# A change to a kernel

A Trainium2 kernel in raw Bass. Each change is traced through the code before it is run; then its result is given, and at the end why.

## The inputs

From the reference program:

~~~python
D_MODEL = 1024
BATCH = 1
SEQ = 256
DEPTH = 2
N_HEADS = 8
N_KV_HEADS = 2
HEAD_DIM = 64
ATTN_WIDTH = N_HEADS * HEAD_DIM
KV_WIDTH = N_KV_HEADS * HEAD_DIM
WINDOW = 128
ROT_DIM = HEAD_DIM // 4
ROPE_THETA = 500000.0
HGRN_HEADS = 4
HGRN_HEAD_DIM = 128
HGRN_WIDTH = HGRN_HEADS * HGRN_HEAD_DIM
CHUNK = 64
NORM_EPS = 1e-6
MASK_VALUE = -1e30
SPLITS = (ATTN_WIDTH, KV_WIDTH, KV_WIDTH, ATTN_WIDTH,
          HGRN_WIDTH, HGRN_WIDTH, HGRN_WIDTH, HGRN_WIDTH,
          D_MODEL, D_MODEL)
IN_WIDTH = 2 * ATTN_WIDTH + 2 * KV_WIDTH + 4 * HGRN_WIDTH + 2 * D_MODEL
DEPTH_2 = 1
N_ATT_HEADS = 8
ATT_WIDTH = N_ATT_HEADS * HEAD_DIM
Q_BLOCK = 128
CONV_WIDTH = 512
CONV_K = 3
N_GROUPS = 4
EXPERTS_PER_GROUP = 4
N_EXPERTS = N_GROUPS * EXPERTS_PER_GROUP
TOP_K_IN_GROUP = 2
D_EXPERT = 256
PLE_DIM = 256
EPS = 1e-6
NEG_INF = -1e30
PROJ_SIZES = (ATT_WIDTH, ATT_WIDTH, ATT_WIDTH, N_ATT_HEADS,
              CONV_WIDTH, CONV_WIDTH, CONV_WIDTH, D_MODEL, D_MODEL)
def setup_inputs(seed=0):
    out = dict(first_inputs(seed))
    for name, value in second_inputs(seed + 1).items():
        if name != "x":
            out[name + "_2"] = value
    return out
def setup_inputs(seed=0):
    import zlib
    import numpy as np
    out = dict(_drawn_inputs(seed))
    spreads = {}
    factors = {'attn_sinks': 8.0,
     'lb_logits': 6.515,
     'q_norm_g_2': 3.968,
     'k_norm_g_2': 4.785,
     'b_rg_2': 3.176,
     'b_re_2': 21.435,
     'ple_norm_g_2': 6.364}
    for name, (base, spread) in spreads.items():
        noise = np.random.default_rng([zlib.crc32(name.encode()), seed]).standard_normal(out[name].shape)
        drawn = base * np.exp(spread * noise) if base else spread * noise
        out[name] = __import__('jax').numpy.asarray(drawn.astype(out[name].dtype))
    for name, factor in factors.items():
        out[name] = (out[name] * factor).astype(out[name].dtype)
    return out
~~~

## The kernel

This version passes the check below. Parts that the changes do not touch are left out, as marked.

~~~python
from contextlib import ExitStack
import numpy as np
import concourse.bass as bass
from concourse import mybir
F32 = mybir.dt.float32
F32R = mybir.dt.float32r
I32 = mybir.dt.int32
U8 = mybir.dt.uint8
ALU = mybir.AluOpType
ACT = mybir.ActivationFunctionType
AX = mybir.AxisListType.X
P = 128
TT = 2
D = 1024
HEAD = 64
KT = D // P
W = 512
RING = 3
# ... lines 19 to 45 left out
STEPS = 16
def step_tiles():
    out = []
    for s in range(STEPS):
        out += [("up0", s), ("up1", s)]
        if s >= 2:
            out.append(("down", s - 2))
    return out + [("down", STEPS - 2), ("down", STEPS - 1)]
EXPERT_TILES = step_tiles()
# ... lines 55 to 60 stand in the diff
    return t - RING if t < TM + RING else None if t == TM + RING else t - RING - 1
def loads_of(t):
    return sum(slot(u) == slot(t) for u in range(t + 1))
# ... lines 64 to 105 left out
def build(nc, A, out):
    ctx = ExitStack()
    with ctx:
# ... lines 109 to 144 left out
        ident = sb("ident", [P, P])
# ... lines 146 to 156 left out
        ones = sb("ones", [P, P])
# ... lines 158 to 161 left out
        hst = sb("hst", [P, 32])
# ... lines 163 to 171 left out
        one = sb("one", [P, 4])
# ... lines 173 to 215 left out
        tri = sc128[:, 0:256]
# ... lines 217 to 224 left out
        pl, pg = pl_t, pg_t
# ... lines 226 to 245 left out
        ghot, unequal = part(790, TT, 4), part(800, 4)
        shifted, exps_ = part(450, 40), part(490, 40)
        sq_a, sq_b, is_at = part(534, 4, 4), part(550, 4, 4), part(566, 4, 4)
        by_size, minus_at, order, before = part(582, 4), part(586, 4), part(590, 4), part(594, 4)
        at_group, pairs = part(804, 4, 4), part(820, 4, 2)
        slot_of_g, slot_of, share = part(598, TT, 4), part(606, TT), part(608, TT, 4)
        full, full2, four, at_hot = part(616, TT, 4, 4), part(648, TT, 4, 4), part(680, TT, 4), part(688, TT, 4)
        weights, slots = part(696, TT, 17), part(730, 2, 17)
        slot_id, group_id = part(764, 2), part(766, 4)
# ... lines 255 to 260 stand in the diff
        aux_ready = [sem(f"aux_ready{i}") for i in range(2)]
        aux_free = [sem(f"aux_free{i}") for i in range(2)]
        in_norm_w, in_rows, in_pos, in_sinks, in_small, in_fw, in_p = (
            sem(n) for n in ("in_norm_w", "in_rows", "in_pos", "in_sinks", "in_small", "in_fw", "in_p"))
        in_x = [sem(f"in_x{h}") for h in range(2)]
        x_ready, std_ready = sem("x_ready"), sem("std_ready")
        hT_hi_ready, hT_lo_ready = sem("hT_hi_ready"), sem("hT_lo_ready")
        names = ("ident_ready", "iota_ready", "amask_ready", "cols_ready", "setup_pe", "lb_in", "lb_exp",
# ... lines 269 to 271 left out
                 "qk_ready", "v_ready", "qT_ready", "kT_ready", "S_ready", "p_ready", "sinkexp_in",
                 "sinkexp_ready", "pT_ready", "z_ready", "g_ready", "gate_in", "gate_ready", "osq_ready", "oss_ready",
                 "ostd_ready", "b_ready", "bT_hi_ready", "bT_lo_ready", "a_ready", "aT_hi_ready", "aT_lo_ready",
# ... lines 275 to 285 stand in the diff
        def tile_width(tile):
            return tile[2] * tile[4]
        rows = [("norm_w", A["norm_w"].rearrange("l (k c) -> (l k) c", c=P)),
# ... lines 289 to 296 left out
        def load_rows(engine, some, loaded):
            for name, src in some:
                a = COL_AT[name]
                dst = colrows[a:a + COL_COUNT[name], :]
                if src.shape[1] < P:
                    dst = dst.rearrange("r (two c) -> r two c", two=2)
                    src = src.unsqueeze(1).broadcast_to([1, 2, HEAD])
                engine.dma_start(dst, src).then_inc(loaded, 16)
        def load_x(engine, h):
            c = slice(h * W, (h + 1) * W)
# ... lines 307 to 310 left out
        def _(sp):
            def load(t, halves, sofar):
                sp.wait_ge(lo_split, sofar + 1)
                sp.sem_inc(S["load_begun"], 1)
                (dst, src), second = halves
                if t % NT1 == 0:
                    sp.dma_start(dst, src).then_inc(S["half_loaded"], 16)
                    sp.sem_inc(raw_loaded[slot(t)], 16)
                else:
                    sp.dma_start(dst, src).then_inc(raw_loaded[slot(t)], 16)
                sp.dma_start(*second).then_inc(raw_loaded[slot(t)], 16)
            def halves(t, tile, layer=None):
                matrix, k0, nk, col, width = tile
                w = A[matrix] if layer is None else A[matrix][layer]
                src = w[k0 * P:(k0 + nk) * P, col:col + width].rearrange("(k p) n -> p k n", p=P)
                dst = raws[slot(t)][:, 0:nk * width].rearrange("p (k n) -> p k n", n=width)
                return [(dst[:, 0:nk // 2], src[:, 0:nk // 2]), (dst[:, nk // 2:nk], src[:, nk // 2:nk])]
            def load_late(t, halves_):
                if slot_before(t) is not None:
                    sp.wait_ge(lo_split, RING + slot_before(t) + 1)
                else:
                    sp.wait_ge(S["router_ready"], 1)
                for dst, src in halves_:
                    sp.dma_start(dst, src).then_inc(raw_loaded[slot(t)], 16)
            def expert_halves(t, e, part):
                if part == "down":
                    src = A["w_down_2"][e].rearrange("(p k) n -> p (k n)", k=2)
# ... lines 338 to 349 left out
            for h in range(2):
                sp.dma_start(f_bias[64 * h:64 * h + 8, :], A["b_f_2"].unsqueeze(1)).then_inc(S["f_bias_in"], 16)
            for a, n, src in ((8, 4, A["b_rg_2"]), (12, 16, A["b_re_2"])):
                sp.dma_start(bias[:, a:a + n], src.partition_broadcast(P)).then_inc(in_small, 16)
            sp.dma_start(wf[:], A["w_in_2"][:, 1536:1544].rearrange("(k p) n -> p k n", p=P)).then_inc(in_small, 16)
            sp.dma_start(wr[:, :, 0:4], A["w_rg_2"].rearrange("(k p) n -> p k n", p=P)).then_inc(in_small, 16)
            sp.dma_start(wr[:, :, 4:20], A["w_re_2"].rearrange("(k p) n -> p k n", p=P)).then_inc(in_small, 16)
            for i in range(NT2):
                load(T2 + i, halves(T2 + i, B2_TILES[i]), T2 + i)
                if i == 0:
                    sp.wait_ge(hT_lo_ready, 4 * KT)
                    sp.dma_start(fw, A["final_norm_w"].partition_broadcast(P)).then_inc(in_fw, 16)
                if i == 1:
                    sp.wait_ge(S["b_ready"], 2)
                    sp.dma_start(p_tok, A["p_2"].rearrange("(t p) n -> p t n", p=P)).then_inc(in_p, 16)
            src = A["w_ple_2"].rearrange("(k p) n -> p k n", p=P)
            dst = raws[slot(TM)].rearrange("p (k n) -> p k n", n=D)
            load_late(TM, [(dst[:, k], src[:, k]) for k in range(2)])
            sp.wait_ge(S["order_ready"], 1)
            first = []
            for key in EXPERT_TILES:
                kind, s = key
                t = AT_TILE[key]
                if kind == "up0" and s < 4:
                    first.append(sp.value_load(order_i[:, s:s + 1], min_val=0, max_val=3))
                part = {"up0": 0, "up1": 1, "down": "down"}[kind]
# ... lines 376 to 396 stand in the diff
            def step(ins):
                angle_count[0] += 1
                ins.then_inc(S["angle_chain"], 1)
                pool.wait_ge(S["angle_chain"], angle_count[0])
            def rope_angles():
# ... lines 402 to 408 left out
                step(pool.tensor_scalar(rope_t[:, 1], rope_t[:, 1], 12582912.0, None, ALU.add))
# ... lines 410 to 416 left out
                step(pool.tensor_scalar(rope_t[:, 4], rope_t[:, 0], np.pi / 2, None, ALU.add))
# ... lines 418 to 422 left out
            pool.memset(ident[:], 0.0).then_inc(S["pool_chain"], 1)
# ... lines 424 to 444 left out
            pool.dma_start(ffn_gain[:], A["ffn_norm_g_2"].rearrange("(p k) -> p k", k=KT)).then_inc(S["ffn_gain_in"], 16)
# ... lines 446 to 450 left out
            pool.memset(tri, 1.0).then_inc(S["pool_chain"], 1)
# ... lines 452 to 456 left out
            pool.affine_select(out=sel3, in_=sel3, compare_op=ALU.not_equal, fill=-1.0, base=-64,
                               pattern=[[-1, 8], [0, P]], channel_multiplier=1).then_inc(S["selneg_ready"], 1)
            pool.affine_select(out=tri[:, 0:P], in_=tri[:, 0:P], compare_op=ALU.is_ge, fill=0.0, base=0,
                               pattern=[[1, P]], channel_multiplier=-1).then_inc(S["tri_ready"], 1)
# ... lines 461 to 467 left out
            pool.tensor_tensor(pairs, at_group[:, :, 0:2], at_group[:, :, 2:4], ALU.add).then_inc(S["order_chain"], 1)
            pool.wait_ge(S["order_chain"], 2)
            pool.tensor_tensor(order, pairs[:, :, 0], pairs[:, :, 1], ALU.add).then_inc(S["order_chain"], 1)
            pool.wait_ge(S["order_chain"], 3)
            pool.tensor_copy(order_i, order[0:1, :]).then_inc(S["order_ready"], 1)
        @block.tensor
        def _(pe):
# ... lines 475 to 478 left out
            def products(dst, lhs, k, tt, rhs, start, stop):
                a_hi = lhs[0][:, k, tt * P:(tt + 1) * P]
                a_lo = lhs[1][:, k, tt * P:(tt + 1) * P]
                pe.matmul(dst, a_hi, rhs[0], start=start, stop=False, skip_group_check=True)
                pe.matmul(dst, a_hi, rhs[1], start=False, stop=False, skip_group_check=True)
                return pe.matmul(dst, a_lo, rhs[0], start=False, stop=stop, skip_group_check=True)
            def tile_parts(t, n, width=2048):
                return [w[slot(t)][:, 0:width].rearrange("p (k n) -> p k n", n=n) for w in (his, los)]
            def use_tile(t, sofar, body, n, width=2048, first_half=None):
                if first_half is None:
                    pe.wait_ge(lo_split, sofar + (RING + 1))
                body(tile_parts(t, n, width)).then_inc(tile_done, 1)
            def products_T(dst, w, k, c, acts, start, stop):
                cs = slice(c * P, (c + 1) * P)
# ... lines 493 to 495 left out
            def first_products(dst, w, acts, acts_wait, first_half):
                pe.wait_ge(S["half_hi"], first_half)
                for k in range(2):
                    acts_wait(k)
                    for c in range(4):
                        cs = slice(c * P, (c + 1) * P)
# ... lines 502 to 509 left out
            def group_T(tiles, first, sofar, acts, turn, acts_wait=None, between=None, mid=None, first_half=None):
                pair, value = turn
                pe.wait_ge(mm_free[pair], value)
                for j in range(len(tiles)):
                    def body(parts):
# ... lines 515 to 533 left out
            def group(tiles, first, sofar, lhs, turn, lhs_wait=None, between=None, mid=None, in_aux=False, first_half=None):
# ... lines 535 to 537 left out
                for j, tile in enumerate(tiles):
# ... lines 539 to 541 left out
                    def body(parts):
# ... lines 543 to 565 left out
            def transposes(turn, blocks):
                ps = begin(turn)
# ... lines 568 to 574 left out
            def spread_r(turn, n):
                pe.wait_ge(S["diag_ready"], n)
                ps = begin(turn)
# ... lines 578 to 580 left out
            hT, aT, bT = (hT_hi, hT_lo), (aT_hi, aT_lo), (bT_hi, bT_lo)
# ... lines 582 to 585 left out
            def score_unit(turn, u, qpart, kpart, bias2):
                ps = begin(turn)
# ... lines 588 to 600 left out
            def pv(turn, u, n, vpart):
                pe.wait_ge(S["pT_ready"], n * 3 + (u + 1))
                ps = begin(turn)
# ... lines 604 to 624 left out
            with pe.Fori(0, 2) as L:
                def job(name):
                    return AUX1.turn(name, L)
                def level(j):
                    name = f"L{j}"
                    pe.wait_ge(S["W_ready"], level_count(j, L))
                    ps = begin(job(name))
# ... lines 632 to 642 left out
                def hgrn_out():
# ... lines 644 to 646 left out
                    ps = begin(job("OH"))
# ... lines 648 to 721 left out
            def forget_logits():
                pe.wait_ge(S["wf_lo_ready"], 1)
                ps = begin(job("FL"))[:, 0:256]
# ... lines 725 to 735 left out
            def scores2(u):
                if u == 0:
# ... lines 738 to 740 left out
                    pe.wait_ge(S["selneg_ready"], 1)
# ... lines 742 to 780 left out
            for i, name in enumerate(("o0", "o1")):
                group(B2_TILES[t:t + 2], T2 + t, T2 + t, hT, MM2.turn(name), hT_part(5) if i == 0 else None,
# ... lines 783 to 785 left out
            def router(half):
                pe.wait_ge(S["xT_ready"], 4 * half + 4)
                if half == 0:
                    pe.wait_ge(in_small, 16 * 5)
                for tt in range(TT):
                    for k in range(4 * half, 4 * half + 4):
                        last = pe.matmul(logits_at[:, tt * W:tt * W + 20], xT[:, k, tt * P:(tt + 1) * P], wr[:, k, :],
                                         start=k == 0, stop=k == KT - 1, skip_group_check=True)
                if half == 1:
                    last.then_inc(S["router_ready"], 1)
# ... lines 796 to 806 stand in the diff
                for tt in range(TT):
                    last = products(mm[c][:, tt * W:(tt + 1) * W], aT, 2 + k, tt,
                                    [q[:, k, c * W:(c + 1) * W] for q in tile_parts(TM, D)], k == 0, k == 1)
# ... lines 810 to 819 left out
            ple(1, 1).then_inc(tile_done, 1)
            pe.wait_ge(S["pick_ready"], 2)
            pe.wait_ge(S["x_hi_ready"], 2)
            pe.wait_ge(S["x_lo_ready"], 2)
            for h in range(2):
                pe.wait_ge(S["ple_taken"], h + 1)
                for i, (x_part, tt) in enumerate(((x_hi, 0), (x_hi, 1), (x_lo, 0), (x_lo, 1))):
# ... lines 827 to 832 left out
            def slot_products():
                pe.wait_ge(S["slot_diag_ready"], 1)
# ... lines 835 to 846 left out
            def up(s, part):
# ... lines 848 to 856 left out
                for k in range(4):
                    if s == 0:
                        pe.wait_ge(hT_lo_ready, 6 * KT + 4 * part + k + 1)
                        if k < 3:
                            pe.wait_ge(S["quarter_lo"], 3 * part + k + 1)
# ... lines 862 to 865 left out
                    for w in WINDOWS[s % 4]:
# ... lines 867 to 870 left out
                        last = pe.matmul(dst, a_lo, q[0][:, k], start=False, stop=part == 1 and k == 3,
                                         skip_group_check=True)
                last.then_inc(tile_done, 1)
# ... lines 874 to 882 left out
            def down(s):
# ... lines 884 to 886 left out
                parts = tile_parts(t, D)
# ... lines 888 to 894 left out
                last.then_inc(tile_done, 1)
            for s in range(STEPS):
# ... lines 897 to 900 left out
                if s >= 2:
                    down(s - 2)
            hidden_T(STEPS - 1)
            down(STEPS - 2)
            down(STEPS - 1)
            for w in range(2):
                for c in range(2):
                    bank = aux[0] if c == 0 else mm[0]
# ... lines 909 to 912 left out
                    for tt in range(TT):
                        for i, y in enumerate((y_hi[w], y_lo[w])):
                            last = pe.matmul(bank[:, tt * W:(tt + 1) * W], pick_T[:, w, tt * P:(tt + 1) * P],
                                             y[:, c * W:(c + 1) * W], start=w == 0 and i == 0, stop=w == 1 and i == 1,
                                             skip_group_check=True)
# ... lines 918 to 927 stand in the diff
                for j in range(2):
                    t = TG + 2 * c + j
                    def body(parts):
                        for k in range(4):
                            if c == 0:
                                pe.wait_ge(hT_lo_ready, 7 * KT + 4 * j + k + 1)
                            for tt in range(TT):
                                last = products(bank[:, tt * W:(tt + 1) * W], hT, 4 * j + k, tt, [q[:, k, :] for q in parts],
# ... lines 936 to 949 stand in the diff
            load_rows(act, rows[:1], in_norm_w)
            act.wait_ge(S["consts_ready"], 1)
            act.activation(hst[:, 31:32], one[:, 1:2], ACT.Copy)
            chain = [0]
            def link(ins):
                chain[0] += 1
                ins.then_inc(S["act_chain"], 1)
                act.wait_ge(S["act_chain"], chain[0])
            def release(ins, free, value, event):
                ins.then_inc(free, 1)
                act.wait_ge(free, value + 1)
                act.sem_inc(event, 1)
            def hi(t, width, sofar, loads):
                act.wait_ge(raw_loaded[slot(t)], loads)
                act.wait_ge(tile_done, sofar + 1)
                act.activation(w_hi[:, slot(t), 0:width], raw[:, slot(t), 0:width], ACT.Copy).then_inc(hi_split, 1)
            def hi_in_halves(t, sofar, loads, n):
                act.wait_ge(S["half_loaded"], n * 16 + 16)
                act.wait_ge(tile_done, sofar + 1)
                act.activation(w_hi[:, slot(t), 0:1024], raw[:, slot(t), 0:1024], ACT.Copy).then_inc(S["half_hi"], 1)
                act.wait_ge(raw_loaded[slot(t)], loads)
                act.activation(w_hi[:, slot(t), 1024:2048], raw[:, slot(t), 1024:2048], ACT.Copy).then_inc(hi_split, 1)
            def squares(h, halves):
                if halves is not None:
                    act.wait_ge(x_ready, halves)
                for tt in range(TT):
                    ins = act.activation(E[0][:, tt * W:(tt + 1) * W], x[:, tt, h * W:(h + 1) * W], ACT.Square,
                                         accum_out=st[:, 2 * h + tt:2 * h + tt + 1])
                link(ins)
                if h == 0:
                    link(act.activation(st[:, 4:6], st[:, 0:2], ACT.Identity, bias=one[:, 0:1], scale=1.0 / D))
            def root():
                for tt in range(TT):
                    ins = act.activation(st[:, 6 + tt:7 + tt], st[:, 2 + tt:3 + tt], ACT.Sqrt, bias=st[:, 4 + tt:5 + tt],
                                         scale=1.0 / D)
                ins.then_inc(std_ready, 1)
            def split_T(turn, h, gains, use):
                pair, value = turn
                act.wait_ge(aux_ready[pair], value)
                for k in range(4):
                    act.activation(hT_hi[:, 4 * h + k, :], aux[pair][:, k * 256:(k + 1) * 256], ACT.Copy,
                                   scale=gains[:, 4 * h + k:4 * h + k + 1]).then_inc(hT_hi_ready, 1)
            def exps(u, n, n_heads):
                act.wait_ge(S["S_ready"], n * 3 + (u + 1))
                w = 1024 // n_heads
                for i in range(n_heads):
                    src = s_ring[:, u % 2, i * w:(i + 1) * w]
# ... lines 997 to 1012 left out
            with act.Fori(0, 2) as L:
# ... lines 1014 to 1059 left out
                def kv_out():
                    pair, value = MM1.turn("kv", L)
                    act.wait_ge(S["k_taken"], L + 1)
                    for tt in range(TT):
                        ins = act.activation(v_sb[:, tt, :], mm[pair][:, tt * W + P:tt * W + 2 * P], ACT.Copy,
                                             scale=r[:, tt:tt + 1])
# ... lines 1066 to 1087 left out
                def b_split():
                    pair, value = AUX1.turn("BT", L)
                    act.wait_ge(aux_ready[pair], value)
                    act.activation(bT_hi[:, :, :].rearrange("p a b -> p (a b)"), aux[pair][:, :], ACT.Copy,
                                   scale=lcols[:, 8:9]).then_inc(S["bT_hi_ready"], 1)
# ... lines 1093 to 1163 left out
            def head_norm(i, name):
# ... lines 1165 to 1167 left out
                for tt in range(TT):
                    ins = act.activation(E[0][:, tt * W:(tt + 1) * W], mm[pair][:, tt * W:(tt + 1) * W], ACT.Square,
                                         scale=r[:, tt:tt + 1])
# ... lines 1171 to 1202 left out
            def hi_late(t):
                act.wait_ge(raw_loaded[slot(t)], 32 * loads_of(t))
                if slot_before(t) is not None:
                    act.wait_ge(tile_done, RING + slot_before(t) + 1)
# ... lines 1207 to 1209 left out
            def router_in(h):
                pair, value = AUX2.turn("R%d" % h)
                act.wait_ge(aux_ready[pair], value)
                for k in (0, 1):
                    act.activation(xT[:, 4 * h + k, :], aux[pair][:, k * 256:(k + 1) * 256], ACT.Copy,
                                   scale=gains_of("ffn_norm")[:, 4 * h + k:4 * h + k + 1]).then_inc(S["xT_ready"], 1)
            def root_table():
                act.activation(hst[:, 31:32], one[:, 1:2], ACT.Sqrt)
            def x_high(h):
                act.wait_ge(x_ready, 7 + h)
# ... lines 1220 to 1234 left out
            for c in range(2):
                if c == 0:
                    act.wait_ge(S["ple_done"], 1)
                else:
                    act.wait_ge(tile_done, TM + RING + 1)
                act.activation(pl[:, :, c * W:(c + 1) * W], mm[c][:, :].rearrange("p (t n) -> p t n", t=TT), ACT.Copy
                               ).then_inc(S["ple_taken"], 1)
            act.wait_ge(S["pick_ready"], 2)
            for tt in range(TT):
                ins = act.activation(diag[:, tt, :], ident[:], ACT.Copy, scale=slot_of[:, tt:tt + 1])
            ins.then_inc(S["slot_diag_ready"], 1)
            act.wait_ge(S["ffn_gain_in"], 16)
            def high_quarter(t, k):
                ins = act.activation(quarter(his[slot(t)], k), quarter(raws[slot(t)], k), ACT.Copy)
                ins.then_inc(S["quarter_hi"] if k < 3 else hi_split, 1)
            for h in range(2):
# ... lines 1251 to 1257 stand in the diff
                    act.activation(hT_hi[:, 4 * h + k, :], mm[h][:, k * 256:(k + 1) * 256], ACT.Copy,
                                   scale=ffn_gain[:, 4 * h + k:4 * h + k + 1]).then_inc(hT_hi_ready, 1)
            act.wait_ge(raw_loaded[slot(TM + 2)], 32 * loads_of(TM + 2))
# ... lines 1261 to 1266 stand in the diff
            def silu(s):
                act.wait_ge(tile_done, RING + AT_TILE["up1", s] + 1)
                for w in WINDOWS[s % 4]:
                    src = aux[0][:, w * W:w * W + 256] if s % 4 == 0 else aux[s % 2][:, 0:256]
                    ins = act.activation(sil[:, s % 2, w, :], src, ACT.Silu, scale=slots[:, w, 16:17])
                ins.then_inc(S["sil_ready"], 1)
            def eT_part(t, s):
                if s % 4 == 0:
                    return t[:, 0:2, :].rearrange("p a b -> p (a b)"), aux[1][:, W:2 * W]
                c = slice(0, P) if s % 4 == 1 else slice(P, 2 * P)
                return t[:, 0:2, c], aux[1][:, W:2 * W].rearrange("p (a b) -> p a b", a=2)[:, :, c]
            def eT_high(s):
                act.wait_ge(S["eT_ready"], s + 1)
                dst, src = eT_part(bT_hi if s % 2 else aT_hi, s)
                act.activation(dst, src, ACT.Copy).then_inc(S["eT_hi_ready"], 1)
            for s in range(STEPS):
                hi_late(AT_TILE["up0", s] + RING + 1)
                if s >= 1:
# ... lines 1285 to 1293 stand in the diff
            hi_late(TG + 2)
            act.wait_ge(tile_done, RING + AT_TILE["down", 15] + 1)
            for c in range(2):
# ... lines 1297 to 1319 stand in the diff
            def link(ins):
                chain[0] += 1
                ins.then_inc(S["dve_chain"], 1)
                dve.wait_ge(S["dve_chain"], chain[0])
            def release(ins, free, value, event=None):
                ins.then_inc(free, 1)
                dve.wait_ge(free, value + 1)
                if event is not None:
                    dve.sem_inc(event, 1)
            def tt_(out_, a, b, op):
                return dve.tensor_tensor(out_, a, b, op)
# ... lines 1331 to 1337 left out
            def hold(ins):
                setup_count[0] += 1
                ins.then_inc(S["setup_chain"], 1)
                dve.wait_ge(S["setup_chain"], setup_count[0])
# ... lines 1342 to 1355 left out
            dve.sem_inc(lo_split, RING)
# ... lines 1357 to 1360 left out
            def low_in_halves(t, sofar, n):
                dve.wait_ge(S["half_hi"], n + 1)
                tt_(w_lo[:, slot(t), 0:1024], raw[:, slot(t), 0:1024], w_hi[:, slot(t), 0:1024].bitcast(F32), ALU.subtract
                    ).then_inc(S["half_lo"], 1)
# ... lines 1365 to 1369 left out
            dve.sem_inc(S["consts_ready"], 1)
# ... lines 1371 to 1378 left out
            dve.sem_inc(S["gain_now"], 1)
# ... lines 1380 to 1417 left out
            def softmax_in(u, n, turn, sinks):
# ... lines 1419 to 1425 left out
                src = aux[pair][:, :].rearrange("p (h k) -> p h k", h=nh)
# ... lines 1427 to 1470 left out
            def add_x(turn, done, c, banks=mm, free=mm_free):
                pair, value = turn
                dve.wait_ge(tile_done, done)
                cs = slice(c * W, (c + 1) * W)
# ... lines 1475 to 1515 left out
            with dve.Fori(0, 2) as L:
# ... lines 1517 to 1586 left out
                def level_factors(j):
# ... lines 1588 to 1590 left out
                    def half(t, i):
# ... lines 1592 to 1597 left out
                    dve.sem_inc(S["level_seen"], 1)
# ... lines 1599 to 1797 left out
            steps = {
# ... lines 1799 to 1814 left out
                28: [lambda: add_x(MM2.turn("o1"), LAST2["o1"] + RING + 1, 1), lambda: dve.sem_inc(x_ready, 1)],
# ... lines 1816 to 1830 left out
            def constants():
                dve.wait_ge(S["iota_done"], 2)
# ... lines 1833 to 1846 left out
            def split_low(t):
                dve.wait_ge(hi_split, t + RING + 1)
                tt_(los[slot(t)], raws[slot(t)], his[slot(t)].bitcast(F32), ALU.subtract).then_inc(lo_split, 1)
# ... lines 1850 to 1859 left out
            for tt in range(TT):
                ins = dve.scalar_tensor_tensor(out=logits[:, tt, :], in0=aux[AUX2.turn("R0")[0]][:, tt * W:tt * W + 20],
                                               scalar=r[:, tt:tt + 1], in1=bias[:, 8:28], op0=ALU.mult, op1=ALU.add)
            link(ins)
            fives = logits.rearrange("p t (s f) -> p (t s) f", f=4)
            def places(rows, picked, over_, level_, counted_, hot_):
# ... lines 1866 to 1871 left out
                link(tt_(over_, over_, level_, ALU.add))
                link(dve.tensor_reduce(counted_, over_, AX, ALU.add))
                link(ts_(hot_, counted_, picked, ALU.is_lt))
            places(logits[:, :, 0:4], 1.0, full, full2, at_hot, ghot)
            dve.sem_inc(S["ghot_ready"], 1)
# ... lines 1877 to 1883 stand in the diff
            of_h = unequal.unsqueeze(1).broadcast_to([P, 4, 4])
            link(tt_(sq_a, of_h, of_g, ALU.is_gt))
            link(dve.tensor_reduce(by_size, sq_a, AX, ALU.add))
            tt_(is_at, by_size.unsqueeze(1).broadcast_to([P, 4, 4]), group_id.unsqueeze(2).broadcast_to([P, 4, 4]), ALU.is_equal
                ).then_inc(S["at_ready"], 1)
            link(dve.scalar_tensor_tensor(out=minus_at, in0=by_size, scalar=0.0, in1=by_size, op0=ALU.is_equal, op1=ALU.add))
            link(dve.scalar_tensor_tensor(out=minus_at, in0=by_size, scalar=1.0, in1=minus_at, op0=ALU.is_equal,
                                          op1=ALU.subtract))
            at_h = minus_at.unsqueeze(1).broadcast_to([P, 4, 4])
# ... lines 1893 to 1899 stand in the diff
            for tt in range(TT):
                ts_(pick[:, tt, :], iota1[:], slot_of[:, tt:tt + 1], ALU.is_equal).then_inc(S["pick_ready"], 1)
# ... lines 1902 to 1909 left out
            def expert_weights():
                by_expert = taken.rearrange("p (t s) f -> p t s f", t=TT)[:, :, 1:5, :]
                sums = top.rearrange("p (t s) -> p t s", t=TT)
                link(dve.tensor_reduce(top, taken, AX, ALU.add))
                link(dve.tensor_reduce(sums[:, :, 0], ex.rearrange("p (t s) f -> p t s f", t=TT)[:, :, 0, :], AX, ALU.add))
                link(dve.reciprocal(top, top))
                link(tt_(share, ghot, sums[:, :, 0:1].broadcast_to([P, TT, 4]), ALU.mult))
# ... lines 1917 to 1919 left out
                dve.wait_ge(S["at_ready"], 1)
# ... lines 1921 to 1939 left out
            def low_quarter(t, k):
                if k < 3:
                    dve.wait_ge(S["quarter_hi"], 3 * (t - TM - 1) + k + 1)
                else:
                    dve.wait_ge(hi_split, t + RING + 1)
                tt_(quarter(los[slot(t)], k), quarter(raws[slot(t)], k), quarter(his[slot(t)], k).bitcast(F32), ALU.subtract
                    ).then_inc(S["quarter_lo"] if k < 3 else lo_split, 1)
# ... lines 1947 to 1960 left out
            dve.sem_inc(S["slots_taken"], 1)
            split_low(TM + 4)
            def hidden(s):
                dve.wait_ge(S["sil_ready"], s + 1)
                for w in WINDOWS[s % 4]:
                    src = aux[0][:, w * W + 256:(w + 1) * W] if s % 4 == 0 else aux[s % 2][:, 256:W]
# ... lines 1967 to 1972 left out
            def eT_part(t, s):
                if s % 4 == 0:
                    return t[:, 0:2, :].rearrange("p a b -> p (a b)"), aux[1][:, W:2 * W]
                c = slice(0, P) if s % 4 == 1 else slice(P, 2 * P)
                return t[:, 0:2, c], aux[1][:, W:2 * W].rearrange("p (a b) -> p a b", a=2)[:, :, c]
            def eT_rest(s):
                dve.wait_ge(S["eT_hi_ready"], s + 1)
                lo_, hi_ = (bT_lo, bT_hi) if s % 2 else (aT_lo, aT_hi)
                dst, src = eT_part(lo_, s)
                tt_(dst, src, eT_part(hi_, s)[0].bitcast(F32), ALU.subtract).then_inc(S["eT_lo_ready"], 1)
            def y_low(w, c):
                cs = slice(c * W, (c + 1) * W)
                dve.wait_ge(S["y_hi_ready"], 2 * w + c + 1)
                tt_(y_lo[w][:, cs], mm[w][:, cs], y_hi[w][:, cs].bitcast(F32), ALU.subtract).then_inc(S["y_lo_ready"], 1)
            for s in range(STEPS):
                split_low(AT_TILE["up0", s] + RING + 1)
                if s >= 1:
# ... lines 1990 to 2009 stand in the diff
                for k in range(4):
                    kk = 4 * h + k
                    if k % 2 == 0:
                        dve.wait_ge(hT_hi_ready, 7 * KT + kk + 2)
# ... lines 2014 to 2024 stand in the diff
    return (0, 8, 12)[u]
def kernel(**inputs):
# ... lines 2027 to 2041 left out
~~~

## The check

Each version is built for the chip and then run in the instruction-level simulator with its race detector on. The run must end, and the outputs must be finite and agree with the reference within bounds. A version can fail by a data race, a semaphore race, a deadlock, NaN or inf, wrong values, a read of memory that it has not written, or a refusal by the build. The simulator fills memory that was never written with NaN and refuses most reads of bytes that still belong to an earlier tile.

## Change 1, to the kernel above

~~~diff
--- before.py
+++ after.py
@@ -55,6 +55,8 @@
 AT_TILE = {key: TM + 1 + i for i, key in enumerate(EXPERT_TILES)}
 TG = TM + 1 + len(EXPERT_TILES)
 WINDOWS = [(0, 1), (0,), (1,), (1,)]
+LAST_PIECES = [(0, 0, W), (1, 0, W // 2), (1, W // 2, W)]
+OUT_PIECES = [(tt, 0, W) for tt in range(TT)] + [(tt, W + a, W + b) for tt, a, b in LAST_PIECES]
 def slot(t):
     return t % RING if t < TM + RING else RING if t == TM + RING else slot(t - RING - 1)
 def slot_before(t):
@@ -255,6 +257,7 @@
         below = part(774, 4, 4)
         mm = [ctx.enter_context(nc.psum_tensor(f"mm{i}", [P, 1024], F32)) for i in range(2)]
         aux = [ctx.enter_context(nc.psum_tensor(f"aux{i}", [P, 1024], F32)) for i in range(2)]
+        last_out = [mm[0][:, 0:W], mm[0][:, W:W + W // 2], mm[1][:, 0:W // 2]]
         raw_loaded = [sem(f"raw_loaded{i}") for i in range(RING + 1)]
         hi_split, lo_split, tile_done = sem("hi_split"), sem("lo_split"), sem("tile_done")
         mm_free = [sem(f"mm_free{i}") for i in range(2)]
@@ -275,11 +278,11 @@
                  "wf_zero", "wf_hi_ready", "wf_lo_ready", "f_bias_in", "f_abs", "f_exp", "cT_ready", "qsq_ready", "qss_ready",
                  "qstd_ready", "q2_ready", "y_ready", "x1_ready",
                  "pT_lo_ready", "xT_ready", "x_hi_ready", "x_lo_ready", "router_ready", "shift_ready", "exp_ready",
-                 "ffn_gain_in", "iota_done", "consts_ready", "ghot_ready", "rank_ready", "order_ready", "at_ready", "order_chain", "pick_ready", "slot_diag_ready",
+                 "ffn_gain_in", "iota_done", "consts_ready", "ghot_ready", "rank_ready", "total_ready", "order_ready", "at_ready", "order_chain", "pick_ready", "slot_diag_ready",
                  "weights_ready", "slots_ready", "slots_taken", "gather_ready", "ple_done", "ple_taken",
                  "sil_ready", "hid_ready", "eT_ready", "eT_hi_ready", "eT_lo_ready", "y_hi_ready", "y_lo_ready",
                  "scatter_ready", "tail_T_ready", "pg_half",
-                 "pg_ready", "final_ready", "out_done", "selneg_ready", "tri_ready", "setup_chain", "angle_chain", "level_seen", "load_begun", "first_loaded0", "first_loaded1", "first_loaded2", "first_loaded3", "quarter_hi", "quarter_lo", "half_loaded", "half_hi", "half_lo",
+                 "pg_ready", "final_ready", "out_done", "selneg_ready", "tri_ready", "setup_chain", "angle_chain", "level_seen", "load_begun", "first_loaded0", "first_loaded1", "quarter_hi", "quarter_lo", "half_loaded", "half_hi", "half_lo",
                  "dve_chain", "act_chain", "pool_chain")
         S = {n: sem(n) for n in names}
         block = ctx.enter_context(nc.Block())
@@ -376,21 +379,19 @@
                 pieces = expert_halves(t, first[s % 4] * 4 + s // 4, part)
                 if t == TM + 1:
                     sp.wait_ge(lo_split, RING + slot_before(t) + 1)
-                    for k in range(4):
+                    for half in range(2):
                         for dst, src in pieces:
-                            c = slice(k * 256, (k + 1) * 256)
-                            sp.dma_start(dst[:, c], src[:, c]).then_inc(S["first_loaded%d" % k], 16)
+                            c = slice(half * W, (half + 1) * W)
+                            sp.dma_start(dst[:, c], src[:, c]).then_inc(S["first_loaded%d" % half], 16)
                     sp.sem_inc(raw_loaded[slot(t)], 32)
                 else:
                     load_late(t, pieces)
             for i, tile in enumerate(group_tiles("w_pg_2", 0, W, KT) + group_tiles("w_pg_2", W, W, KT)):
                 load_late(TG + i, halves(TG + i, tile))
-            for c in range(2):
-                for tt in range(TT):
-                    sp.wait_ge(S["final_ready"], 2 * c + tt + 1)
-                    sp.dma_start(out[tt * P:(tt + 1) * P, c * W:(c + 1) * W], x[:, tt, c * W:(c + 1) * W]
-                                 ).then_inc(S["out_done"], 16)
-            sp.wait_ge(S["out_done"], 64)
+            for i, (tt, a, b) in enumerate(OUT_PIECES):
+                sp.wait_ge(S["final_ready"], i + 1)
+                sp.dma_start(out[tt * P:(tt + 1) * P, a:b], x[:, tt, a:b]).then_inc(S["out_done"], 16)
+            sp.wait_ge(S["out_done"], 16 * len(OUT_PIECES))
         @block.gpsimd
         def _(pool):
             angle_count = [0]
@@ -796,11 +797,13 @@
             def ranks():
                 pe.wait_ge(S["ghot_ready"], 1)
                 ps = aux[1]
-                pe.matmul(ps[:, 0:4], tri[:, 0:P], ghot[:, 0, :], start=True, stop=True)
-                pe.matmul(ps[:, 8:12], ones[:], ghot[:, 0, :], start=True, stop=False)
-                pe.matmul(ps[:, 8:12], tri[:, 0:P], ghot[:, 1, :], start=False, stop=True)
                 pe.matmul(ps[:, 16:20], ones[:], ghot[:, 0, :], start=True, stop=False)
-                pe.matmul(ps[:, 16:20], ones[:], ghot[:, 1, :], start=False, stop=True).then_inc(S["rank_ready"], 1)
+                pe.matmul(ps[:, 16:20], ones[:], ghot[:, 1, :], start=False, stop=True).then_inc(S["total_ready"], 1)
+                ps = aux[0]
+                pe.matmul(ps[:, 0:8], tri[:, 0:P], ghot.rearrange("p t g -> p (t g)"), start=True, stop=False,
+                          skip_group_check=True)
+                pe.matmul(ps[:, 4:8], ones[:], ghot[:, 0, :], start=False, stop=True, skip_group_check=True
+                          ).then_inc(S["rank_ready"], 1)
             def ple(c, k):
                 if k == 0:
                     pe.wait_ge(mm_free[c], MM2.turn(("o0", "o1")[c])[1] + 1)
@@ -918,10 +921,12 @@
                     if w == 1:
                         last.then_inc(S["scatter_ready"], 1)
             for h in range(2):
-                pe.wait_ge(x_ready, 9 + h)
                 dst = aux[1] if h == 0 else mm[1]
-                for i, (k, tt) in enumerate((k, tt) for k in range(4 * h, 4 * h + 4) for tt in range(TT)):
-                    last = pe.transpose(dst[:, i * P:(i + 1) * P], x[:, tt, k * P:(k + 1) * P], ident[:])
+                for tt in range(TT):
+                    pe.wait_ge(x_ready, 9 + 2 * h + tt)
+                    for k in range(4):
+                        last = pe.transpose(dst[:, k * 256 + tt * P:k * 256 + (tt + 1) * P],
+                                            x[:, tt, (4 * h + k) * P:(4 * h + k + 1) * P], ident[:])
                 last.then_inc(S["tail_T_ready"], 1)
             for c in range(2):
                 bank = aux[0] if c == 0 else mm[0]
@@ -936,14 +941,14 @@
                                                 j == 0 and k == 0, j == 1 and k == 3)
                         return last
                     def last_body(parts):
-                        for tt in range(TT):
+                        for i, (tt, a, b) in enumerate(LAST_PIECES):
                             for k in range(4):
-                                last = products(bank[:, tt * W:(tt + 1) * W], hT, 4 + k, tt, [q[:, k, :] for q in parts],
-                                                False, k == 3)
-                            if tt == 0:
+                                last = products(last_out[i], hT, 4 * j + k, tt, [q[:, k, a:b] for q in parts],
+                                                j == 0 and k == 0, j == 1 and k == 3)
+                            if j == 1 and i < 2:
                                 last.then_inc(S["pg_half"], 1)
                         return last
-                    use_tile(t, t, body if t < TG + 3 else last_body, W)
+                    use_tile(t, t, body if c == 0 else last_body, W)
         @block.scalar
         def _(act):
             act.sem_inc(hi_split, RING)
@@ -1251,7 +1256,7 @@
                 if h == 1:
                     act.wait_ge(tile_done, RING + slot_before(TM + 1) + 1)
                     for k in range(4):
-                        act.wait_ge(S["first_loaded%d" % k], 32)
+                        act.wait_ge(S["first_loaded%d" % (k // 2)], 32)
                         high_quarter(TM + 1, k)
                 act.wait_ge(S["gather_ready"], h + 1)
                 for k in range(4):
@@ -1261,6 +1266,7 @@
             act.wait_ge(tile_done, RING + slot_before(TM + 2) + 1)
             for k in range(4):
                 high_quarter(TM + 2, k)
+            act.activation(hst[:, 31:32], one[:, 1:2], ACT.Silu)
             hi_late(TM + 3)
             hi_late(TM + 4)
             act.wait_ge(S["slots_taken"], 1)
@@ -1285,9 +1291,10 @@
                     eT_high(s - 1)
                 silu(s)
                 hi_late(AT_TILE["up1", s] + RING + 1)
+                if s == STEPS - 1:
+                    eT_high(s)
                 if s >= 2 and AT_TILE["down", s - 2] + RING + 1 < TG + 4:
                     hi_late(AT_TILE["down", s - 2] + RING + 1)
-            eT_high(STEPS - 1)
             act.wait_ge(tile_done, RING + AT_TILE["down", 13] + 1)
             for c in range(2):
                 act.activation(y_hi[0][:, c * W:(c + 1) * W], mm[0][:, c * W:(c + 1) * W], ACT.Copy).then_inc(S["y_hi_ready"], 1)
@@ -1297,23 +1304,27 @@
                 act.activation(y_hi[1][:, c * W:(c + 1) * W], mm[1][:, c * W:(c + 1) * W], ACT.Copy).then_inc(S["y_hi_ready"], 1)
             hi_late(TG + 3)
             for h in range(2):
-                squares(h, 9 + h)
                 act.wait_ge(S["tail_T_ready"], h + 1)
                 src = aux[1] if h == 0 else mm[1]
                 for k in range(4):
                     kk = 4 * h + k
                     act.activation(hT_hi[:, kk, :], src[:, k * 256:(k + 1) * 256], ACT.Copy,
                                    scale=gains_of("ple_norm")[:, kk:kk + 1]).then_inc(hT_hi_ready, 1)
+            for h in range(2):
+                squares(h, 10 + 2 * h)
             root()
             act.wait_ge(S["r_ready"], 6)
-            for c in range(2):
-                for tt in range(TT):
-                    if c == 1 and tt == 0:
-                        act.wait_ge(S["pg_half"], 1)
-                    else:
-                        act.wait_ge(tile_done, TG + 2 * c + (RING + 2))
-                    act.activation(pg[:, tt, c * W:(c + 1) * W], (aux[0] if c == 0 else mm[0])[:, tt * W:(tt + 1) * W],
-                                   ACT.Sigmoid, scale=r[:, tt:tt + 1]).then_inc(S["pg_ready"], 1)
+            act.wait_ge(tile_done, TG + (RING + 2))
+            for tt in range(TT):
+                act.activation(pg[:, tt, 0:W], aux[0][:, tt * W:(tt + 1) * W], ACT.Sigmoid, scale=r[:, tt:tt + 1]
+                               ).then_inc(S["pg_ready"], 1)
+            for i, (tt, a, b) in enumerate(LAST_PIECES):
+                if i < 2:
+                    act.wait_ge(S["pg_half"], i + 1)
+                else:
+                    act.wait_ge(tile_done, TG + 2 + (RING + 2))
+                act.activation(pg[:, tt, W + a:W + b], last_out[i], ACT.Sigmoid, scale=r[:, tt:tt + 1]
+                               ).then_inc(S["pg_ready"], 1)
         @block.vector
         def _(dve):
             chain = [0]
@@ -1877,7 +1888,7 @@
             link(dve.tensor_reduce(top, fives, AX, ALU.max))
             tt_(shifted.rearrange("p (s f) -> p s f", f=4), fives, top.unsqueeze(2).broadcast_to([P, 10, 4]), ALU.subtract
                 ).then_inc(S["shift_ready"], 1)
-            dve.wait_ge(S["rank_ready"], 1)
+            dve.wait_ge(S["total_ready"], 1)
             link(dve.scalar_tensor_tensor(out=unequal, in0=aux[1][:, 16:20], scalar=4.0, in1=group_id, op0=ALU.mult,
                                           op1=ALU.subtract))
             of_g = unequal.unsqueeze(2).broadcast_to([P, 4, 4])
@@ -1893,7 +1904,8 @@
             link(tt_(sq_b, at_h, minus_at.unsqueeze(2).broadcast_to([P, 4, 4]), ALU.is_gt))
             link(tt_(sq_b, sq_b, aux[1][:, 16:20].unsqueeze(1).broadcast_to([P, 4, 4]), ALU.mult))
             link(dve.tensor_reduce(before, sq_b, AX, ALU.add))
-            link(tt_(slot_of_g, aux[1][:, 0:16].rearrange("p (t n) -> p t n", t=TT)[:, :, 0:4],
+            dve.wait_ge(S["rank_ready"], 1)
+            link(tt_(slot_of_g, aux[0][:, 0:8].rearrange("p (t n) -> p t n", t=TT),
                      before.unsqueeze(1).broadcast_to([P, TT, 4]), ALU.add))
             link(tt_(slot_of_g, slot_of_g, ghot, ALU.mult))
             link(dve.tensor_reduce(slot_of, slot_of_g, AX, ALU.add))
@@ -1990,20 +2002,20 @@
                     eT_rest(s - 1)
                 hidden(s)
                 split_low(AT_TILE["up1", s] + RING + 1)
-                if s >= 2 and AT_TILE["down", s - 2] + RING + 1 < TG + 4:
+                if 2 <= s < STEPS - 1:
                     split_low(AT_TILE["down", s - 2] + RING + 1)
             eT_rest(STEPS - 1)
-            for c in range(2):
-                y_low(0, c)
-            split_low(TG + 2)
-            for c in range(2):
-                y_low(1, c)
+            for w in range(2):
+                for c in range(2):
+                    y_low(w, c)
+                if w == 0:
+                    split_low(TG + 1)
             for c in range(2):
                 dve.wait_ge(S["scatter_ready"], c + 1)
                 cs = slice(c * W, (c + 1) * W)
-                link(tt_(x[:, :, cs], x[:, :, cs], (aux[0] if c == 0 else mm[0])[:, :].rearrange("p (t n) -> p t n", t=TT), ALU.add))
-                dve.sem_inc(x_ready, 1)
-            split_low(TG + 3)
+                for tt in range(TT):
+                    tt_(x[:, tt, cs], x[:, tt, cs], (aux[0] if c == 0 else mm[0])[:, tt * W:(tt + 1) * W], ALU.add
+                        ).then_inc(x_ready, 1)
             for h in range(2):
                 dve.wait_ge(S["tail_T_ready"], h + 1)
                 src = aux[1] if h == 0 else mm[1]
@@ -2014,11 +2026,12 @@
                     dve.scalar_tensor_tensor(out=hT_lo[:, kk, :], in0=src[:, k * 256:(k + 1) * 256],
                                              scalar=gains_of("ple_norm")[:, kk:kk + 1], in1=hT_hi[:, kk, :].bitcast(F32),
                                              op0=ALU.mult, op1=ALU.subtract).then_inc(hT_lo_ready, 1)
+            split_low(TG + 2)
+            split_low(TG + 3)
             compute_r(5)
-            for c in range(2):
-                for tt in range(TT):
-                    dve.wait_ge(S["pg_ready"], 2 * c + tt + 1)
-                    cs = slice(c * W, (c + 1) * W)
+            for i, (tt, a, b) in enumerate(OUT_PIECES):
+                    dve.wait_ge(S["pg_ready"], i + 1)
+                    cs = slice(a, b)
                     link(tt_(pg[:, tt, cs], pg[:, tt, cs], pl[:, tt, cs], ALU.mult))
                     tt_(x[:, tt, cs], x[:, tt, cs], pg[:, tt, cs], ALU.add).then_inc(S["final_ready"], 1)
 def a_at(u):
~~~

### Trace

1. Hunks in order.
- Constants: `LAST_PIECES` (3 entries) and `OUT_PIECES` (5), plus `last_out`, views of `mm[0]` and `mm[1]`.
- Names: `total_ready` added, `first_loaded2/3` removed.
- SP: TM+1 arrives in two column halves, not four quarters; five output stores.
- PE `ranks`: totals stay in `aux[1][16:20]`, ranks go to `aux[0][0:8]`.
- PE tail: transposes per `tt`; `last_body` runs for both c=1 tiles.
- ACT: `first_loaded` index k//2, an added Silu, `eT_high(15)` earlier, tail squares later, five sigmoids.
- DVE: `total_ready`/`rank_ready` waits, ranks read from `aux[0]`, splits of TG+1..TG+3 later, unlinked x adds, five final pieces.

2. First load. The old quarter k was columns `k*256:(k+1)*256` of both pieces, two DMAs, 32 counts. The new half 0 is 0:512, half 1 is 512:1024, again two DMAs and 32 each. The old waits tied quarter k to columns k*256; quarters 0 and 1 now wait on half 0, quarters 2 and 3 on half 1. `wait_ge(..., 32)` needs the full count of both DMAs, so no partial completion meets it. The body of `quarter` is left out, but the old pairing fixes its footprint.

3. Rank arithmetic. Old: 0:4 = tri·g0; 8:12 = ones·g0 + tri·g1. New: one matmul gives tri·[g0,g1] in 0:8, then ones·g0 is added on 4:8. `part(790, TT, 4)` is contiguous, so the (t g) view has 8 columns. The Trainium skill's PSUM page says start clears the written quadrants' bits over the bank and sets those of the written columns, so the second matmul, without start, accumulates on 4:8. The DVE view (t n), t=2, n=4 picks 0:4 and 4:8. The values agree.

4. Is `aux[0]` free when `ranks` runs? PE first waits `ghot_ready`. DVE raises it after `places`, which follows the linked logits read. The router transposes were consumed before `xT_ready` was met. Does anything overwrite `aux[0]` before DVE has read it? PE waits `pick_ready` 2 ahead of the gather, and `pick` depends on the linked `slot_of_g` read; the printed `ple` writes go to `mm[c]`. Lines 810 to 819 are left out and show no other writer. While DVE reads `aux[1]` totals after `total_ready`, PE writes `aux[0]`, a different bank. The DVE wait on `rank_ready` now stands directly before the moved read.

5. Added Silu. It reads `one[:,1:2]`, already read by the first Copy, and writes `hst[:,31:32]`, the scratch column of that Copy and of `root_table`. No printed consumer reads it. It leaves no undefined value and alters no count.

6. Tile numbers as offsets from TM+1: up0(15)=43, up1(15)=44, down(13)=45, down(14)=46, down(15)=47, TG=48. DVE splits, by trip:
- s=2: 4+4, 5+4, 6+4.
- s=14: 44, 45, 46.
- s=15: 47, 48; 49 is skipped.
Then come `eT_rest(15)`, `y_low(0,*)`, 49 (TG+1), `y_low(1,*)`, and after the tail lows 50 and 51. Each tile is split once and in ascending order, so the `lo_split` counts keep their meaning.

7. Can moving `eT_high(15)` ahead of ACT's split 49 deadlock? It needs PE's `hidden_T(15)`, which follows down(13). down(13) needs split 45, made in DVE trip 14. `hidden(15)` needs `silu(15)`, earlier on ACT. DVE then does split 48, whose high part precedes `eT_high(15)`, and `eT_rest(15)`. down(14) and down(15) need 46 and 47, both split already. No cycle. SP loads 49, 50 and 51 after splits 45, 46 and 47, all made inside the loop. ACT's high part for 49 waits for down(13)'s `tile_done`; `y_hi[0]` follows, so `y_low(0)` can run before split 49.

8. x adds. The old tail raised `x_ready` to 9 and 10; the new one gives 9, 10 for c=0 and 11, 12 for c=1. PE waits 9+2h+tt: 9, 10, 11, 12. Squares wait 10 and 12, each covering both rows of its half. Old transpose i=2(k-4h)+tt sat at columns i·128, that is k·256+tt·128 with local k; the new formula is the same. Does the missing `link` leave the final x add unordered against this add? The final add waits `pg_ready`; the sigmoid that raises it follows squares that waited `x_ready` 12, so the older writes are complete. The increments sit on the adds themselves.

9. Tail dependencies. Does placing splits 50 and 51 after the lows starve PE? PE's c=0 tiles need only splits 48 and 49 plus `hT_lo_ready`. The lows need `tail_T_ready` and ACT's highs, and ACT reaches those after the high part of 51, whose slot waits on down(15). PE c=1 then gets 50 and 51. `compute_r(5)` comes after, needing ACT's `root`, which stands behind the tail highs and the squares that wait on x. Squares keep their own links, and `root` still follows both.

10. `last_body` banks. `last_out` holds `mm[0]` 0:512 (its first bank), `mm[0]` 512:768 (its second) and `mm[1]` 0:256 (first bank of `mm[1]`). For j=0 each piece starts at k=0; for j=1 none starts and each stops at k=3. No start clears another piece's bits. The index `4*j + k` covers all eight K tiles. Piece widths 512, 256, 256 match `q[:, k, a:b]`.

11. Is `mm[1]` still being read when piece 2 starts? Its readers are the h=1 tail highs and lows. PE's c=0, j=1, k=3 wait is `7*KT + 8`, so all eight lows are complete, each following its high. The scatter in `mm[0]` was read by the c=1 adds, covered by `x_ready` 12; that in `aux[0]` by 10.

12. Reads against writes. `pg_half` rises only at j=1, to 1 then 2. ACT's first piece reads bank one of `mm[0]` while PE is in bank two; the second reads bank two while PE is in `mm[1]`. The third waits `tile_done` TG+RING+4, equal to tile TG+3's count RING+t+1. The c=0 wait TG+RING+2 matches TG+1. The skill's rule of guarding by bank is kept.

13. Output. `pg_ready` receives 2+3=5, `final_ready` 5, `out_done` 80 = 16·5. The slices (0,0:512), (1,0:512), (0,512:1024), (1,512:768), (1,768:1024) tile all of x once.

14. The riskiest new access is the rank write in `aux[0]`. It opens behind `ghot_ready` and closes with `pick_ready`, with only the left-out PE lines unconfirmed. The next is `mm[1]` for the last piece, closed by the eighth tail low. No count, bank or order examined fails, so the forecast is a pass.

Verdict before the run: it passes the check (chance of passing: 84 in 100).

### Result

The version passed the check. It also gave the right result on a Trainium2 chip.

## Why change 1 passed

A near version failed with a data race:

~~~text
PsumBankConflict: PSUM bank conflict (core 0): Activation READ(mm0) and the earlier PE WRITE(mm0) both use PSUM bank 1, partitions 0-31, and nothing orders them: the earlier instruction is PE instruction #4841 and engine Activation is only synchronized with PE instructions through #4829.
Prior Instruction I-5213 :  PE Matmult out=[dt.float32@mm0_set+768:[[1024, 128], [1, 256]]] in=[dt.float32r@sb_w_hi_set+3840:[[6144, 128], [1, 256]], dt.float32r@sb_hT_lo_set+1920:[[2048, 128], [1, 128]]] start_tensor_calc=False stop_tensor_calc=True tile_size=(128, 128) tile_position=(0, 0)  update:S[tile_done]++1
[cut]
~~~

From that version to this one:

~~~diff
--- before.py
+++ after.py
@@ -258,4 +258,5 @@
         mm = [ctx.enter_context(nc.psum_tensor(f"mm{i}", [P, 1024], F32)) for i in range(2)]
         aux = [ctx.enter_context(nc.psum_tensor(f"aux{i}", [P, 1024], F32)) for i in range(2)]
+        last_out = [mm[0][:, 0:W], mm[0][:, W:W + W // 2], mm[1][:, 0:W // 2]]
         raw_loaded = [sem(f"raw_loaded{i}") for i in range(RING + 1)]
         hi_split, lo_split, tile_done = sem("hi_split"), sem("lo_split"), sem("tile_done")
@@ -941,12 +942,12 @@
                         return last
                     def last_body(parts):
-                        for tt, a, b in LAST_PIECES:
+                        for i, (tt, a, b) in enumerate(LAST_PIECES):
                             for k in range(4):
-                                last = products(bank[:, tt * W + a:tt * W + b], hT, 4 + k, tt, [q[:, k, a:b] for q in parts],
-                                                False, k == 3)
-                            if b < W or tt == 0:
+                                last = products(last_out[i], hT, 4 * j + k, tt, [q[:, k, a:b] for q in parts],
+                                                j == 0 and k == 0, j == 1 and k == 3)
+                            if j == 1 and i < 2:
                                 last.then_inc(S["pg_half"], 1)
                         return last
-                    use_tile(t, t, body if t < TG + 3 else last_body, W)
+                    use_tile(t, t, body if c == 0 else last_body, W)
         @block.scalar
         def _(act):
@@ -1323,5 +1324,5 @@
                 else:
                     act.wait_ge(tile_done, TG + 2 + (RING + 2))
-                act.activation(pg[:, tt, W + a:W + b], mm[0][:, tt * W + a:tt * W + b], ACT.Sigmoid, scale=r[:, tt:tt + 1]
+                act.activation(pg[:, tt, W + a:W + b], last_out[i], ACT.Sigmoid, scale=r[:, tt:tt + 1]
                                ).then_inc(S["pg_ready"], 1)
         @block.vector
~~~

The easiest break is the overlap of PE and ACT in the last output columns. ACT applies its sigmoid to one piece while PE still forms the next, so neighbouring pieces need separate banks. `last_out` provides this: piece 0 is `mm[0]` 0:512, piece 1 is `mm[0]` 512:768, piece 2 is `mm[1]` 0:256. When `pg_half` reaches 2, ACT reads piece 1 in the second bank of `mm[0]` and PE writes only `mm[1]`.

The near version put piece 2 at `mm[0]` 768:1024, in piece 1's bank. The message names a PE write at mm0+768 with `update:S[tile_done]++1`, and ACT synchronized only through #4829. From #4829 to #4841 is 12 matmuls, exactly piece 2 (4 k times 3 products). The ACT read is likely the piece 1 sigmoid. Disjoint columns do not help: the message and the Trainium skill's PSUM page both guard by bank and quadrant.

Besides `pg_half` rising only at j=1, the move needs two more things. `mm[1]` must be drained, which `pe.wait_ge(hT_lo_ready, 7 * KT + 4 * j + k + 1)` gives at 7*KT + 8. Both K tiles must go to the new place, which `body if c == 0 else last_body` and `4 * j + k` do, with one start per bank. The near version on a chip: not run.

The trace in hindsight. The forecast was right. Steps 10 to 12 decide it: they place the three pieces in three banks, find `mm[1]` drained at 7*KT + 8, and pair each ACT read with the bank PE is then writing. Recounted and agreeing: TG at offset 48, splits 44, 45, 46 and then 47, 48, `x_ready` 9 to 12, `tile_done` TG+RING+4, `out_done` 80. Step 14 ranked the `aux[0]` rank write above the last piece's bank, where the near version broke. Step 2 rested on the left-out body of `quarter`, step 4 on the left-out PE lines 810 to 819; the pass settles both doubts for the checker, and the chip run gave the right result.

To carry over. When a matmul output is cut into pieces so that ScalarE can read one while TensorE writes the next, check that the two pieces lie in different PSUM banks, not merely different columns. If a piece moves to another tensor, check that its old readers are done and that every K tile accumulates there with one start.
